# A change to a kernel

A Trainium2 kernel in Tile for eight cores. Each change is traced through the code before it is run; then its result is given, and at the end why.

## The inputs

From the reference program:

~~~python
D_MODEL = 1024
BATCH = 1
SEQ = 256
DEPTH = 2
HEAD_DIM = 64
EPS = 1e-6
WIN_Q_HEADS = 6
WIN_KV_HEADS = 2
WIN_GROUP = WIN_Q_HEADS // WIN_KV_HEADS
WINDOW = 128
WIN_BLOCK = WINDOW
DIFF_HEADS = 4
DIFF_QK_DIM = HEAD_DIM // 2
DIFF_V_DIM = HEAD_DIM
Q_BLOCK = 128
DN_HEADS = 6
DN_DK = HEAD_DIM
DN_DV = HEAD_DIM
DN_CHUNK = 64
CONV_W = 5
WIN_WIDTH = WIN_Q_HEADS * HEAD_DIM
DIFF_WIDTH = DIFF_HEADS * DIFF_V_DIM
DN_WIDTH = DN_HEADS * DN_DV
MIX_WIDTH = WIN_WIDTH + DIFF_WIDTH + DN_WIDTH
IN_SPLITS = (
    WIN_Q_HEADS * HEAD_DIM,
    WIN_KV_HEADS * HEAD_DIM,
    WIN_KV_HEADS * HEAD_DIM,
    DIFF_HEADS * 2 * DIFF_QK_DIM,
    DIFF_HEADS * 2 * DIFF_QK_DIM,
    DIFF_HEADS * DIFF_V_DIM,
    DN_HEADS * (2 * DN_DK + DN_DV),
    DN_HEADS * DN_DV,
    2 * DN_HEADS,
    2 * DN_HEADS,
)
MIX_IN = sum(IN_SPLITS)
D_FF = 2752
kernel_name = 'hybrid_parallel_head_encoder'
~~~

The reference program's inputs, by name, type and shape, before any split over the cores:

~~~text
x: bfloat16 [1, 256, 1024]
ln_ffn1: bfloat16 [2, 1024]
ffn1_w_in: bfloat16 [2, 1024, 5504]
ffn1_w_out: bfloat16 [2, 2752, 1024]
ln_mix: bfloat16 [2, 1024]
w_mix_in: bfloat16 [2, 1024, 2968]
conv_w: bfloat16 [2, 5, 1152]
sink_logits: bfloat16 [2, 6]
diff_lambda: bfloat16 [2, 4, 32]
diff_norm_g: bfloat16 [2, 64]
dn_A_log: bfloat16 [2, 2, 6]
dn_dt_bias: bfloat16 [2, 2, 6]
dn_norm_g: bfloat16 [2, 64]
w_mix_out: bfloat16 [2, 1024, 1024]
ln_ffn2: bfloat16 [2, 1024]
ffn2_w_in: bfloat16 [2, 1024, 5504]
ffn2_w_out: bfloat16 [2, 2752, 1024]
ln_final: bfloat16 [1024]
~~~

## The kernel

This version passes the check below. Parts that the changes do not touch are left out, as marked.

~~~python
import math
import numpy as np
import concourse.bass as bass
from concourse import dve_ops, mybir
ALU = mybir.AluOpType
AF = mybir.ActivationFunctionType
AX = mybir.AxisListType
BF = mybir.dt.bfloat16
F32 = mybir.dt.float32
F16 = mybir.dt.float16
G = [list(range(8))]
EIGHT = ("core_a", "core_b", "hbm")
NEG = -1.0e30
EPS = 1e-6
HC = (115, 115, 114)
def input_shard_spec():
    return {
        "ffn1_w_out": (None, None, EIGHT),
        "ffn2_w_out": (None, None, EIGHT),
        "w_mix_in": (None, EIGHT, None),
        "w_mix_out": (None, None, EIGHT),
    }
# ... lines 23 to 41 left out
def kernel(tc, ins, outs):
    nc = tc.nc
    V, S, PE, P, SY = nc.vector, nc.scalar, nc.tensor, nc.gpsimd, nc.sync
# ... lines 45 to 47 left out
    def table(name, arr):
        arr = arr.reshape(arr.shape[0], -1)
        tabs[name] = nc.inline_tensor(np.ascontiguousarray(arr), name=name)
        return tabs[name]
# ... lines 52 to 57 left out
    NOSYNC = mybir.DependencyInfo(mybir.DependencyClass.Sync, mybir.DependencyReason.DATA)
    with (
        tc.sbuf_pool(name="cst", bufs=1) as cst,
        tc.sbuf_pool(name="wts", bufs=1) as wts,
        tc.sbuf_pool(name="rcv", bufs=1) as rcv,
        tc.sbuf_pool(name="wk", bufs=2) as wk,
        tc.sbuf_pool(name="w1", bufs=1) as w1p,
        tc.psum_pool(name="ps", bufs=8) as psp,
    ):
        idf = cst.tile([128, 128], F32, name="idf")
        S.dma_start(out=idf[:], in_=t_id[:, :])
        tri = cst.tile([128, 2, 128], BF, name="tri")
        S.dma_start(out=tri[:].rearrange("p a b -> p (a b)"), in_=t_tri[:, :])
        gr = cst.tile([13, 128], BF, name="gr")
        S.dma_start(out=gr[0:8], in_=ins["ln_ffn1"][0, :].rearrange("(c p) -> c p", p=128))
        S.preload_act_table_set("natural_log_exp_and_others")
        pid = SY.snap(SY.partition_id())
        hd = SY.snap(pid % 6)
        dh = SY.snap(pid // 2)
        zw = cst.tile([128, 512], BF, name="zw")
        V.memset(zw[:], 0.0)
        def warm(n, dep=None, w=512):
            wb_ = psp.tile([128, 512], F32, name="bank")
            for _ in range(n):
                i = PE.matmul(wb_[:, 0:w], lhsT=zw[:, 0:128], rhs=zw[:, 0:w], start=True, stop=True)
                if dep is not None:
                    tc.add_manual_dep(i.ins, dep.ins.name, NOSYNC, reason="order")
        def order(i, dep):
            tc.add_manual_dep(i.ins, dep.ins.name, NOSYNC, reason="order")
            return i
        def bank():
            return psp.tile([128, 512], F32, name="bank")
        pid_a = P.snap(P.partition_id())
        hd_a = P.snap(pid_a % 6)
        def cload(name, tab, shape, dt=BF, dep=None, pool=cst, eng=SY):
            t = pool.tile(shape, dt, name=name)
            flat = t[:] if len(shape) == 2 else t[:].rearrange(
                {3: "p a b -> p (a b)", 4: "p a b c -> p (a b c)", 5: "p a b c d -> p (a b c d)"}[len(shape)])
            i = eng.dma_start(out=flat, in_=tab[:, :])
            if dep is not None:
                tc.add_manual_dep(i.ins, dep.ins.name, NOSYNC, reason="pace")
            return t
        def load_rows():
            cr = cst.tile([10, 192], BF, name="cr")
            P.dma_start(out=cr[:].rearrange("a (s c) -> a s c", s=3),
                         in_=ins["conv_w"][:].rearrange("l t (s c) -> (l t) s c", s=3)[:, :, bass.ds(hd_a * 64, 64)])
            sr = cst.tile([1, 266], BF, name="sr")
# ... lines 105 to 108 left out
            nr = cst.tile([4, 64], BF, name="nr")
# ... lines 110 to 116 left out
        xt = [w1p.tile([128, 1024], BF, name=f"zm{h}") for h in range(2)]
        for h in range(2):
            SY.dma_start(out=xt[h][:], in_=x[0, h * 128 : (h + 1) * 128, :])
        cr, nr, sr = load_rows()
        wi, wo = {}, {}
        def load_wi(name, l, dep=None):
            t = wts.tile([128, 8, 688], BF, name=f"wi_{name}")
            w = ins[f"{name}_w_in"]
            for k in range(2):
                for c in range(0, 8, 2):
                    i = SY.dma_start(
                        out=t[:, c : c + 2, k * 344 : (k + 1) * 344],
                        in_=w[l, c * 128 : (c + 2) * 128, bass.ds(pid * 344 + k * 2752, 344)].rearrange(
# ... lines 130 to 132 left out
                    if dep is not None:
                        tc.add_manual_dep(i.ins, dep.ins.name, NOSYNC, reason="pace")
            wi[name, l] = t
        def load_wo(name, l, dep=None):
            t = wts.tile([115, 8, 3, 128], BF, name=f"wo_{name}")
            w = ins[f"{name}_w_out"][l].rearrange("(r h) f -> r h f", r=8)
            ii = []
            ii.append(SY.dma_start(out=t[:, :, 0:2, :].rearrange("p r c f -> p r (c f)"),
                                   in_=w[:, 0:230, :].rearrange("r (p c) f -> p r (c f)", c=2)))
            ii.append(SY.dma_start(out=t[0:114, :, 2, :], in_=w[:, 230:344, :].rearrange("r p f -> p r f")))
            if dep is not None:
                for i in ii:
                    tc.add_manual_dep(i.ins, dep.ins.name, NOSYNC, reason="pace")
            wo[name, l] = t
# ... lines 147 to 149 left out
        def load_wm(l, dep=None):
            t = w1p.tile([128, 2968], BF, name="wmraw")
            for a, b in ((1408, 2968), (0, 1408)):
                i = SY.dma_start(out=t[:, a:b], in_=ins["w_mix_in"][l][:, a:b])
                if dep is not None:
                    tc.add_manual_dep(i.ins, dep.ins.name, NOSYNC, reason="pace")
            wmraw[l] = t
        def pack_wm(l, part, engs):
            src = wmraw[l]
            if l not in wpk:
                wpk[l] = (w1p.tile([128, 8, 132], BF, name="wpka"), w1p.tile([128, 8, 512], BF, name="wpkb"))
            pk = wpk[l][part]
            n = [0]
            def cp(o, i):
                e = engs[n[0] % len(engs)]
                n[0] += 1
                (e.copy if e is S else e.tensor_copy)(o, i)
            def six(off, base):
                cp(pk[:, 0:6, off : off + 64], src[:, base : base + 384].rearrange("p (r c) -> p r c", c=64))
                cp(pk[:, 6:8, off : off + 64], src[:, base : base + 128].rearrange("p (r c) -> p r c", c=64))
            def kv(off, base):
                for a, b, s in ((0, 3, 0), (3, 6, 1), (6, 8, 0)):
                    cp(pk[:, a:b, off : off + 64],
                       src[:, base + 64 * s : base + 64 * s + 64].unsqueeze(1).broadcast_to([128, b - a, 64]))
            def pair(off, base):
                cp(pk[:, :, off : off + 64].rearrange("p (a b) c -> p a b c", b=2),
                   src[:, base : base + 256].rearrange("p (a c) -> p a c", c=64).unsqueeze(2).broadcast_to([128, 4, 2, 64]))
            if part == 0:
                six(0, 1408)
                six(64, 1792)
                for a, b in ((0, 6), (6, 8)):
                    (P if engs[0] is P else V).tensor_scalar(out=pk[:, a:b, 128:130], in0=src[:, 2944:2956].rearrange("p (j r) -> p r j", j=2)[:, 0 : b - a],
                                    scalar1=-1.0, scalar2=None, op0=ALU.mult)
                    cp(pk[:, a:b, 130:132], src[:, 2956:2968].rearrange("p (j r) -> p r j", j=2)[:, 0 : b - a])
            else:
                six(0, 2176)
                six(64, 2560)
# ... lines 187 to 192 left out
        def send_wm(l, part):
            send((wma if part == 0 else wmb)[l][:], wpk[l][part][:], rearrange="R p S f -> S p R f")
        wmo = {}
        def load_wmo(l, dep=None):
            a = wts.tile([128, 6, 128], BF, name=f"wmoa{l}")
            b = wts.tile([64, 4, 128], BF, name=f"wmob{l}")
            w = ins["w_mix_out"][l]
            ii = [
                SY.dma_start(out=a[0:64], in_=w[0:384].rearrange("(r p) f -> p r f", p=64)),
                SY.dma_start(out=a[64:128], in_=w[640:1024].rearrange("(r p) f -> p r f", p=64)),
                SY.dma_start(out=b[:], in_=w[384:640].rearrange("(r p) f -> p r f", p=64)),
            ]
            if dep is not None:
                for i in ii:
                    tc.add_manual_dep(i.ins, dep.ins.name, NOSYNC, reason="pace")
# ... lines 208 to 211 left out
        xo = cst.tile([128, 2, 128], BF, name="xo")
        SY.dma_start(out=xo[:], in_=x[0, :, bass.ds(pid * 128, 128)].rearrange("(h p) d -> p h d", p=128))
        def paced(dep, **kw):
            i = SY.dma_start(**kw)
            if dep is not None:
                tc.add_manual_dep(i.ins, dep.ins.name, NOSYNC, reason="pace")
        gcol = {}
        gall = cst.tile([128, 13], F32, name="gall")
        ghalf = cst.tile([128, 13], F32, name="ghalf")
        gfin = cst.tile([128, 128], BF, name="gfin")
        prm = {}
        def lam_init(l):
            return 0.8 - 0.6 * math.exp(-0.3 * l)
        def load_prm():
# ... lines 226 to 230 left out
            pall = cst.tile([128, 330], F32, name="pall")
# ... lines 232 to 234 left out
            sm = cst.tile([128, 2, 14], F32, name="sm")
            V.memset(sm[:, :, 10:12], 0.0)
            V.tensor_copy(sm[:, :, 12:14], pall[:, 68:72].rearrange("p (l j) -> p l j", l=2))
            S.activation(sm[:, :, 1:3], pall[:, 64:68].rearrange("p (l j) -> p l j", l=2), AF.Exp)
            dl = pall[:, 74:330].rearrange("p (a b) -> p a b", b=32)
            pr = cst.tile([128, 4, 32], F32, name="pr")
            V.tensor_tensor(out=pr[:], in0=dl[:, 0::2, :], in1=dl[:, 1::2, :], op=ALU.mult)
            V.reduce_sum(sm[:, :, 8:10], pr[:].rearrange("p (l m) b -> p l m b", l=2), axis=AX.X)
            for l in range(2):
                dq = cst.tile([128, 5, 128], BF, name=f"dgq{l}")
                dv = cst.tile([64, 5, 64], BF, name=f"dgv{l}")
                for t in range(5):
                    sc = pall[:, 5 * l + t : 5 * l + t + 1]
                    if l == 0:
                        S.activation(dq[:, t, :], idb[:], AF.Copy, scale=sc)
                    else:
                        P.tensor_scalar(out=dq[:, t, :], in0=idb[:], scalar1=sc, scalar2=None, op0=ALU.mult)
                for t in range(5):
                    sc = pall[0:64, 16 + 5 * l + t : 17 + 5 * l + t]
                    if l == 0:
                        S.activation(dv[:, t, :], idb[0:64, 0:64], AF.Copy, scale=sc)
                    else:
                        P.tensor_scalar(out=dv[:, t, :], in0=idb[0:64, 0:64], scalar1=sc, scalar2=None, op0=ALU.mult)
                prm[l] = dict(dq=dq, dv=dv, sm=sm[:, l])
# ... lines 259 to 263 left out
            V.tensor_scalar(out=sm[:, :, 1:3], in0=sm[:, :, 1:3], scalar1=-1.0, scalar2=None, op0=ALU.mult)
            S.activation(sm[:, :, 8:10], sm[:, :, 8:10], AF.Exp)
            V.tensor_tensor(out=sm[:, :, 7:8], in0=sm[:, :, 9:10], in1=sm[:, :, 8:9], op=ALU.subtract)
            for l in range(2):
                V.tensor_scalar(out=sm[:, l, 7:8], in0=sm[:, l, 7:8], scalar1=-lam_init(l), scalar2=None, op0=ALU.add)
        idb = cst.tile([128, 128], BF, name="idb")
        V.tensor_copy(idb[:], idf[:])
        idh = cst.tile([128, 128], F16, name="idh")
        x0id = cst.tile([128, 1, 2, 128], F16, name="x0id")
        ura = cst.tile([128, 2, 3, 128], BF, name="ura")
        urb = cst.tile([128, 2, 2, 128], BF, name="urb")
        mk = cst.tile([128, 2, 3, 128], BF, name="mk")
        bo = cst.tile([128, 128], BF, name="bo")
        def late_consts():
# ... lines 278 to 283 left out
            for b in range(2):
                V.tensor_copy(urb[:, :, b, :], tri[:])
                V.tensor_scalar(out=mk[:, :, 2 * b, :], in0=tri[:], scalar1=-1.0, scalar2=-NEG, op0=ALU.add, op1=ALU.mult)
            V.memset(bo[:], 0.0)
            V.memset(bo[0:64, 0:64], 1.0)
            V.memset(bo[64:128, 64:128], 1.0)
        onef = cst.tile([128, 128], F32, name="onef")
        V.memset(onef[:], 1.0)
        oneb = cst.tile([128, 128], BF, name="oneb")
        V.memset(oneb[:], 1.0)
        epsc = cst.tile([128, 1], F32, name="epsc")
        V.memset(epsc[:], EPS)
        qkb = cst.tile([128, 1], F32, name="qkb")
        V.memset(qkb[0:64, :], math.log(0.125))
        V.memset(qkb[64:128, :], 0.0)
        biast = cst.tile([128, 772], F32, name="biast")
        per = biast[:, 768:770]
        ra, rx, rs, ro, rd, rxt = {}, {}, {}, {}, {}, {}
        rf = {}
        bufs = []
        for h in range(2):
            t = rcv.tile([115, 8, 3, 128], BF, name=f"ra{h}")
            bufs += [t[:]]
            for l in range(2):
                for n in ("ffn1", "ffn2"):
                    ra[n, l, h] = t
        for l in range(2):
            for ni, n in enumerate(("mix", "ffn2", "nxt")):
                for h in range(2):
                    if n == "nxt" and l == 1:
                        rx[n, l, h] = rcv.tile([128, 8, 128], BF, name=f"rx_{n}{l}{h}")
                        rf[h] = rcv.tile([128, 8, 1], F32, name=f"rf{h}")
                        bufs += [rx[n, l, h][:], rf[h][:]]
                        continue
                    par = (3 * l + ni) % 2
                    if (par, h) not in rxt:
                        rxt[par, h] = rcv.tile([128, 8, 128], BF, name=f"rx{par}{h}")
                        bufs += [rxt[par, h][:]]
                    rx[n, l, h] = rxt[par, h]
                    rs[n, l, h] = rcv.tile([8, 128], BF, name=f"rs_{n}{l}{h}")
                    bufs += [rs[n, l, h][:]]
            for h in range(2):
                ro[l, h] = rcv.tile([128, 8, 128], BF, name=f"ro{l}{h}")
                bufs += [ro[l, h][:]]
            rd[l] = rcv.tile([64, 8, 128], BF, name=f"rd{l}")
            wma[l] = rcv.tile([128, 8, 132], BF, name=f"wma{l}")
            wmb[l] = rcv.tile([128, 8, 512], BF, name=f"wmb{l}")
            bufs += [rd[l][:], wma[l][:], wmb[l][:]]
        nsem = 62
        with tc.collective(replica_groups=G, shared_outs=bufs, sems=nsem) as cc:
            sem_i = [0]
            def send(dst, src, repeat=None, rearrange=None):
                s = cc.sems[sem_i[0]]
                sem_i[0] += 1
                kw = dict(repeat=repeat) if repeat else dict(rearrange=rearrange)
                inc = cc.remote_dma_broadcast_einops(dst, src, remote_sem=s, **kw)
                cc.wait_inc(s, inc, acquire=[dst])
# ... lines 341 to 344 left out
            g0 = cst.tile([128, 8], F32, name="g0")
            V.tensor_copy(g0[:], b[:, 0:8])
            rstd0 = []
            for h in range(2):
# ... lines 349 to 355 left out
                junk = w1p.tile([128, 1024], BF, name="sw")
                ssc = cst.tile([128, 1], F32, name=f"ssc{h}")
                S.activation(junk[:], xt[h][:], AF.Square, accum_out=ssc[:])
                dg = cst.tile([128, 128], F32, name=f"dg{h}")
# ... lines 360 to 362 left out
                r = wk.tile([128, 128], F32, name="rstd")
                S.activation(r[:], b[:, 0:128], AF.Ln, scale=1.0 / 1024, bias=epsc[:])
                S.activation(r[:], r[:], AF.Exp, scale=-0.5)
                rstd0.append(r)
            warm(3)
            xres = [cst.tile([128, 128], F32, name=f"xres{h}") for h in range(2)]
            gx = [cst.tile([128, 128], F32, name=f"gx{h}") for h in range(2)]
            def own_slices():
# ... lines 371 to 373 left out
                V.tensor_scalar(out=ghalf[:], in0=gall[:], scalar1=0.5, scalar2=None, op0=ALU.mult)
                for key, j in ((("ffn1", 1), 8), (("mix", 0), 9), (("mix", 1), 10), (("ffn2", 0), 11), (("ffn2", 1), 12)):
                    gcol[key] = (gall[:, j : j + 1], ghalf[:, j : j + 1])
                b = bank()
                for h in range(2):
                    PE.matmul(b[:, h * 128 : (h + 1) * 128], lhsT=xo[:, h, :], rhs=idb[:], start=True, stop=True)
                for h in range(2):
                    V.tensor_copy(xres[h][:], b[:, h * 128 : (h + 1) * 128])
                    scale_gx(h, ("mix", 0))
            rs_i = [None]
            def rstd_row(key, dep):
                b = bank()
                order(PE.matmul(b[:, 0:128], lhsT=oneb[0:8, :], rhs=rs[key][:], start=True, stop=True), dep)
                r = wk.tile([128, 128], F32, name="rstd")
                S.activation(r[:], b[:, 0:128], AF.Ln, scale=1.0 / 1024, bias=epsc[:])
                rs_i[0] = S.activation(r[:], r[:], AF.Exp, scale=-0.5)
                return r
            def silu(dst, src, shape, tag, dep=None, mul=V):
                p_, f_ = shape
                c = wk.tile([128, f_], F32, name=f"sc{tag}")
                e = wk.tile([128, f_], F32, name=f"se{tag}")
                i = V.tensor_scalar(out=c[0:p_, :], in0=src, scalar1=-80.0, scalar2=None, op0=ALU.max)
                if dep is not None:
                    order(i, dep)
                S.activation(e[0:p_, :], c[0:p_, :], AF.Exp, scale=-1.0)
                S.activation(e[0:p_, :], e[0:p_, :], AF.Ln, bias=1.0)
                j = S.activation(e[0:p_, :], e[0:p_, :], AF.Exp, scale=-1.0)
                mul.tensor_tensor(out=dst, in0=c[0:p_, :], in1=e[0:p_, :], op=ALU.mult)
                return i, j
            def publish(h, b_ap, factor, key, gk):
                V.scalar_tensor_tensor(out=xres[h][:], in0=b_ap, scalar=float(factor), in1=xres[h][:], op0=ALU.mult, op1=ALU.add)
                xg = wk.tile([128, 128], BF, name="xg")
                V.scalar_tensor_tensor(out=xg[:], in0=b_ap, scalar=gcol[gk][1 if factor == 0.5 else 0],
                                       in1=gx[h][:], op0=ALU.mult, op1=ALU.add)
                send(rx[key + (h,)][:], xg[:], repeat="R p t -> S p R t")
                sq = wk.tile([128, 128], BF, name="sq")
                V.tensor_tensor(out=sq[:], in0=xres[h][:], in1=xres[h][:], op=ALU.mult)
                def fin(dep=None):
                    b2 = bank()
                    i = PE.matmul(b2[0:1, 0:128], lhsT=oneb[:, 0:1], rhs=sq[:], start=True, stop=True)
                    if dep is not None:
                        order(i, dep)
                    ssm[0] = i
                    s1 = wk.tile([1, 128], BF, name="s1")
                    S.copy(s1[:], b2[0:1, 0:128])
                    send(rs[key + (h,)][:], s1[:], repeat="R p t -> S (R p) t")
                pend.append(fin)
            pend, ssm = [], [None]
            def flush(dep=None):
                while pend:
                    pend.pop(0)(dep)
            def scale_gx(h, gk):
                S.activation(gx[h][:], xres[h][:], AF.Copy, scale=gcol[gk][0])
            def ffn(name, l, rhs, rstds, kin, key, gk, last=False, gnext=None, mid=None):
                w = wi[name, l]
                first = None
                rstds = rstds or {}
                r1, late_ = [], None
                for h in range(2):
                    act = wk.tile([115, 3, 128], BF, name="act")
                    for grp in ((0,), (1,), (2,)):
                        n = len(grp)
                        m = HC[grp[0]]
                        b = bank()
                        bv = b[:].rearrange("p (c g t) -> p c g t", c=2, g=2)
                        for ci, c in enumerate(grp):
                            for gu in range(2):
                                base, step = gu * 344 + (c if c < 2 else 230), 2 if c < 2 else 1
                                for k in range(8):
                                    i = PE.matmul(bv[0:m, ci, gu, :], lhsT=w[:, k, base : base + step * (m - 1) + 1 : step],
                                                  rhs=rhs[h][:, k, :], start=(k == 0), stop=(k == 7))
                                    first = first or i
                                if kin is not None and h == 0:
                                    if (c, gu) == (0, 0):
                                        rstds[0] = rstd_row(kin + (0,), i)
                                    if (c, gu) == ((1, 0) if kin[0] == "ffn2" else (2, 0)):
                                        rstds[1] = rstd_row(kin + (1,), i)
                                        r1 = [rs_i[0]]
                        flush(i)
                        g = wk.tile([115, 128], F32, name="fg", bufs=3)
                        i1 = V.custom_op(dve_ops.TENSOR_MUL_SAT, out=g[0:m], in0=b[0:m, 0:128], in1=rstds[h][0:m], s0=3.0e38, s1=-80.0)
                        e = wk.tile([115, 128], F32, name="fe", bufs=3)
                        j = S.activation(e[0:m], g[0:m], AF.Exp, scale=-1.0)
                        if r1 and r1[0] is not None:
                            order(j, r1[0])
                            r1 = [None]
                        if late_ is not None:
                            late_(i1)
                        S.activation(e[0:m], e[0:m], AF.Ln, bias=1.0)
                        S.activation(e[0:m], e[0:m], AF.Exp, scale=-1.0)
                        u = wk.tile([115, 128], F32, name="fu", bufs=3)
                        V.tensor_tensor(out=u[0:m], in0=b[0:m, 128:256], in1=rstds[h][0:m], op=ALU.mult)
                        V.tensor_tensor(out=u[0:m], in0=u[0:m], in1=g[0:m], op=ALU.mult)
                        def late_(dep, act=act, u=u, e=e, m=m, c=grp[0], h=h):
                            i2 = V.tensor_tensor(out=act[0:m, c, :], in0=u[0:m], in1=e[0:m], op=ALU.mult)
                            if dep is not None:
                                order(i2, dep)
                            send(ra[name, l, h][0:m, :, c : c + 1, :], act[0:m, c : c + 1, :], repeat="R p c t -> S p R c t")
                late_(None)
                if mid is not None:
                    mid(i)
                wt = wo[name, l]
                ob_ = [bank(), bank()]
                def outmm(h, cs):
                    for c in cs:
                        for r in range(8):
                            a, ww = ra[name, l, h][0 : HC[c], r, c, :], wt[0 : HC[c], r, c, :]
                            o = PE.matmul(ob_[h][:, 0:128], lhsT=a if last else ww, rhs=ww if last else a,
                                          start=(c == 0 and r == 0), stop=(c == 2 and r == 7))
                    return o
                outmm(0, (0, 1, 2))
                warm(2, outmm(1, (0, 1)), 256)
                for h in range(2):
# ... lines 487 to 489 left out
                    if last:
                        xn = wk.tile([128, 128], F32, name="xn")
                        V.scalar_tensor_tensor(out=xn[:], in0=b[:, 0:128], scalar=0.5, in1=xresT[h][:], op0=ALU.mult, op1=ALU.add)
                        fs = wk.tile([128, 128], BF, name="fs")
                        V.tensor_tensor(out=fs[:], in0=xn[:], in1=gfin[:], op=ALU.mult)
                        send(rx[key + (h,)][:], fs[:], repeat="R p t -> S p R t")
                        sqj = wk.tile([128, 128], BF, name="sq")
                        fss_ = wk.tile([128, 1], F32, name="fsp")
                        S.activation(sqj[:], xn[:], AF.Square, accum_out=fss_[:])
                        send(rf[h][:], fss_[:], repeat="R p t -> S p R t")
                    else:
                        publish(h, b[:, 0:128], 0.5, key, gk)
                        if h == 0:
                            flush()
                        if gnext is not None:
                            scale_gx(h, gnext)
                return first
            def mixer(l, key, gk, gnext, on_conv):
                sm, dgq, dgv = prm[l]["sm"], prm[l]["dq"], prm[l]["dv"]
                wa_, w = wma[l], wmb[l]
                kin = ("mix", l)
                st = {}
                def proj(o, wt, h, lo, dep=None):
                    for k in range(8):
                        i = PE.matmul(o, lhsT=wt[:, k, lo : lo + 128], rhs=rx[kin + (h,)][:, k, :], start=(k == 0), stop=(k == 7))
                        if dep is not None and k == 0:
                            order(i, dep)
                    return i
                def headnorm(src, n, tag):
                    sq = w1p.tile([64, n], BF, name=f"hsq{tag}")
                    i = S.activation(sq[:], src, AF.Square)
                    b = bank()
                    PE.matmul(b[0:64, 0:n], lhsT=oneb[0:64, 0:64], rhs=sq[:], start=True, stop=True)
                    r = w1p.tile([64, n], F32, name=f"hr{tag}")
                    S.activation(r[:], b[0:64, 0:n], AF.Ln, scale=1.0 / 64, bias=epsc[0:64])
                    S.activation(r[:], r[:], AF.Exp, scale=-0.5)
                    return r, i
                rst = w1p.tile([128, 2, 132], F32, name="rstm")
                rr = rst[:, :, 0:128]
                owin = w1p.tile([64, 2, 128], BF, name="owin")
                odn = w1p.tile([128, 2, 128], BF, name="odn")
                bt = w1p.tile([128, 2, 2, 2], F32, name="bt")
                def halves(ap):
                    return ap.rearrange("p (a b) -> p a b", a=2)
                def main():
                    xq = w1p.tile([128, 260], BF, name="xq")
                    V.memset(xq[:, 0:2], 0.0)
                    V.memset(xq[:, 258:260], 0.0)
                    t4 = w1p.tile([128, 2, 4], F32, name="t4")
# ... lines 539 to 563 left out
                    n4 = w1p.tile([128, 2, 4], F32, name="n4")
# ... lines 565 to 567 left out
                    sp = w1p.tile([128, 2, 4], F32, name="sp")
                    V.scalar_tensor_tensor(out=sp[:], in0=t4[:], scalar=0.0, in1=n4[:], op0=ALU.max, op1=ALU.add)
                    gg = w1p.tile([128, 2, 2], F32, name="gg")
                    V.tensor_tensor(out=gg[:], in0=sp[:, :, 2:4], in1=sm[:, 1:3].unsqueeze(1).broadcast_to([128, 2, 2]), op=ALU.mult)
                    ghl = w1p.tile([128, 2, 2, 2], BF, name="ghl")
                    V.tensor_copy(ghl[:, 0], gg[:])
                    V.tensor_tensor(out=ghl[:, 1], in0=gg[:], in1=ghl[:, 0], op=ALU.subtract)
                    sqk = w1p.tile([128, 256], F32, name="sqk")
                    st["silu"] = silu(sqk[:], cq[:, 0:256], (128, 256), "a")
                    S.activation(bt[:, 0], sp[:, :, 0:2], AF.Exp, scale=-1.0)
                    bhl = w1p.tile([128, 2, 2, 2], BF, name="bhl")
# ... lines 579 to 590 left out
                    ngc = w1p.tile([128, 4], F32, name="ngc")
# ... lines 592 to 619 left out
                    s2 = w1p.tile([128, 256], BF, name="s2")
# ... lines 621 to 625 left out
                    rn = w1p.tile([128, 256], F32, name="rn")
# ... lines 627 to 629 left out
                    for d in range(2):
                        dt_ = w1p.tile([128, 3, 128], F16, name=f"dec{d}")
# ... lines 632 to 636 left out
                    for d in range(2):
                        t_ = w1p.tile([128, 3, 128], F16, name=f"decb{d}")
# ... lines 639 to 643 left out
                    kt = w1p.tile([64, 256], F16, name="kt")
                    V.tensor_tensor(out=kt[:], in0=sqk[64:128, :], in1=rn[64:128, :], op=ALU.mult)
                    XY = [bank(), bank()]
# ... lines 647 to 658 left out
                    for d in range(2):
                        t_ = w1p.tile([128, 3, 128], F16, name=f"nt{d}")
# ... lines 661 to 663 left out
                        m_ = w1p.tile([128, 3, 2, 128], F16, name=f"ntm{d}")
# ... lines 665 to 667 left out
                    for d in range(2):
                        u = w1p.tile([128, 2, 128], F16, name=f"ut{d}")
# ... lines 670 to 676 left out
                    def mul(o, lhsT, rhs, acc=False):
                        for m in range(2):
                            i = PE.matmul(o[:, m * 128 : (m + 1) * 128], lhsT=lhsT if lhsT is idh_ else lhsT[:, m, :],
                                          rhs=rhs if rhs is idh_ else rhs[:, m, :], start=not acc, stop=True, skip_group_check=acc)
                        return i
                    def evac(eng, name, src, n=2, pool=None):
                        t_ = (pool or wk).tile([128, n, 128], F16, name=name)
                        (eng.copy if eng is S else eng.tensor_copy)(t_[:].rearrange("p m i -> p (m i)"), src)
                        return t_
                    idh_ = idh[:]
                    D2 = range(2)
                    E = (V, S)
# ... lines 689 to 695 left out
                    Z = [evac(E[d], f"z{d}", b[d][:, 0:256]) for d in D2]
# ... lines 697 to 723 left out
                    T = []
# ... lines 725 to 729 left out
                    T = [evac(E[d], f"xy{d}", XY[d][:], 4) for d in D2]
                    yield 1
                    for j in (1, 2):
                        X, Y = [T[d][:, 0:2] for d in D2], [T[d][:, 2:4] for d in D2]
# ... lines 734 to 763 left out
                        if j == 1:
                            T = [evac(E[d], f"xy{d}", XY[d][:], 4) for d in D2]
                        else:
                            Y = [evac(E[d], f"yt{d}", y_[d]) for d in D2]
# ... lines 768 to 770 left out
                    for d in range(2):
                        b = bank()
                        i = PE.matmul(b[:, 0:64], lhsT=Y[d][:, 0, :], rhs=vb[:, d, d, :], start=True, stop=True)
                        u = w1p.tile([128, 64], BF, name=f"uw{d}")
# ... lines 775 to 777 left out
                    for d in range(2):
                        b = bank()
                        i = PE.matmul(b[:, 0:64], lhsT=nt[d][:, 1, :], rhs=uw[d][:], start=True, stop=True)
                        u = w1p.tile([128, 64], BF, name=f"rv{d}")
# ... lines 782 to 788 left out
                    for d in range(2):
                        b = bank()
                        i = PE.matmul(b[:, 0:64], lhsT=Y[d][:, 1, :], rhs=rv[d][:], start=True, stop=True)
                        u = w1p.tile([128, 64], BF, name=f"un{d}")
# ... lines 793 to 801 left out
                    oz = w1p.tile([64, 256], F32, name="oz")
# ... lines 803 to 806 left out
                def fill():
                    pv = bank()
                    xv = w1p.tile([64, 260], BF, name="xv")
                    zc = w1p.tile([64, 256], F32, name="zc")
# ... lines 811 to 816 left out
                    aq = w1p.tile([128, 256], BF, name="aq")
                    ak = w1p.tile([128, 256], BF, name="ak")
# ... lines 819 to 827 left out
                    def at(lev, i):
                        order(i, zm[lev])
                    zg = w1p.tile([64, 256], F32, name="zg")
                    silu(zg[:], zc[:], (64, 256), "a", zm[0])
                    st["zg"] = zg
                    tv = w1p.tile([128, 2, 128], BF, name="tvv")
# ... lines 834 to 836 left out
                    qt = w1p.tile([64, 256], F16, name="qt")
# ... lines 838 to 845 left out
                    vv = w1p.tile([128, 128], F32, name="vv")
                    silu(vv[:], cv[:, 0:128], (128, 128), "b", mul=P)
                    vb = w1p.tile([128, 2, 2, 64], BF, name="vb")
# ... lines 849 to 851 left out
                    qs = w1p.tile([128, 128], BF, name="qs")
# ... lines 853 to 856 left out
                    dsm = w1p.tile([128, 8], F32, name="dsm")
# ... lines 858 to 860 left out
                    sd = w1p.tile([128, 2, 256], F32, name="zm0")
                    pe = w1p.tile([128, 2, 256], BF, name="pe")
# ... lines 863 to 877 left out
                    for d in range(2):
                        t_ = w1p.tile([128, 3, 128], F16, name=f"pt{d}")
# ... lines 880 to 887 left out
                    wsm = w1p.tile([128, 8], F32, name="wsm")
                    sw = w1p.tile([128, 2, 256], F32, name="zm1")
# ... lines 890 to 894 left out
                    for k in range(8):
                        (PE.matmul(b[:, 0:128], lhsT=rx[kin + (1,)][:, k, :], rhs=w[:, k, 384:512], start=(k == 0), stop=(k == 7)))
                    S.activation(tv[:, 1, :], b[:, 0:128], AF.Copy, scale=rst[:, 1, 128:129])
                    yield
                    V.reciprocal(dsm[:, 4:6], dsm[:, 2:4])
                    V.tensor_tensor(out=dsm[:, 5:6], in0=dsm[:, 5:6], in1=sm[:, 7:8], op=ALU.mult)
                    dd = w1p.tile([128, 2, 128], F16, name="dd")
# ... lines 902 to 904 left out
                    pw = w1p.tile([128, 2, 256], BF, name="pw")
                    for q in range(2):
                        S.activation(pw[:, q, :], sw[:, q, :], AF.Exp, scale=-1.0, bias=wsm[:, q : q + 1], accum_out=wsm[:, 2 + q : 3 + q])
                    S.activation(wsm[:, 4:6], wsm[:, 0:2], AF.Exp, bias=sm[:, 0:1])
                    b = bank()
                    for t in range(2):
                        for m in range(2):
                            (PE.matmul(b[:, t * 128 : (t + 1) * 128], lhsT=pe[:, m, t * 128 : (t + 1) * 128], rhs=dd[:, m, :], start=(m == 0), stop=(m == 1)))
                    pdt = w1p.tile([128, 256], BF, name="pdt")
                    S.copy(pdt[:], b[:, 0:256])
                    yield
                    V.tensor_tensor(out=wsm[:, 2:4], in0=wsm[:, 2:4], in1=wsm[:, 4:6], op=ALU.add)
                    V.reciprocal(wsm[:, 6:8], wsm[:, 2:4])
                    dw = w1p.tile([128, 2, 128], F16, name="dw")
# ... lines 919 to 925 left out
                    dsend = w1p.tile([64, 128], BF, name="dsend")
                    dsi = V.scalar_tensor_tensor(out=dsend[:], in0=bo_[0:64, 0:128], scalar=sm[0:64, 5:6], in1=r[:], op0=ALU.mult, op1=ALU.mult)
                    order(dsi, st["rv"])
                    send(rd[l][:], dsend[:], repeat="R p t -> S p R t")
                    b = bank()
                    for t in range(2):
                        for q in range(2):
                            order(PE.matmul(b[:, t * 256 + q * 128 : t * 256 + (q + 1) * 128], lhsT=pw[:, q, t * 128 : (t + 1) * 128], rhs=dw[:, q, :], start=True, stop=True), st["unm"])
                    pwt = w1p.tile([128, 2, 256], BF, name="pwt")
                    S.copy(pwt[:].rearrange("p t q -> p (t q)"), b[:])
                    yield
                    b = bank()
                    for t in range(2):
                        order(PE.matmul(b[0:64, 0:256], lhsT=tv[:, t, 0:64], rhs=pwt[:, t, :], start=(t == 0), stop=(t == 1)), st["last"])
                    order(V.tensor_copy(owin[:].rearrange("p a b -> p (a b)"), b[0:64, 0:256]), st["un"])
                    for h in range(2):
                        send(ro[l, h][0:64], owin[:, h, :], repeat="R p t -> S p R t")
# ... lines 943 to 951 left out
                wa, wb = wmo[l]
                bb = [bank(), bank()]
                for h in range(2):
                    for d in range(4):
                        i = PE.matmul(bb[h][:, 0:128], lhsT=wb[:, d, :], rhs=rd[l][:, 2 * d + h, :], start=(d == 0), stop=False)
                warm(4, dep=i)
                for h in range(2):
                    for r_ in range(6):
                        i = PE.matmul(bb[h][:, 0:128], lhsT=wa[:, r_, :], rhs=ro[l, h][:, r_, :], start=False, stop=(r_ == 5))
                warm(1, dep=i)
                for h in range(2):
                    publish(h, bb[h][:, 0:128], 1.0, key, gk)
                    flush()
                    warm(1 + h, ssm[0])
                for h in range(2):
                    scale_gx(h, gnext) if gnext is not None else None
                if l == 0:
                    send_wm(1, 0)
                    send_wm(1, 1)
            def mid0(i):
                own_slices()
            late = {}
            def conv0(dep):
                late["lv"] = cload("lv", t_lv, [128, 3, 128], dep=dep)
                paced(dep, out=biast[:], in_=t_bias[bass.ds(pid * 128, 128), :])
                load_wmo(0, dep)
                load_wi("ffn2", 0, dep)
                load_wo("ffn2", 0, dep)
                load_wm(1, dep)
                load_wi("ffn1", 1, dep)
                load_wo("ffn1", 1, dep)
                load_wmo(1, dep)
                paced(dep, out=gfin[:], in_=ins["ln_final"][bass.ds(pid * 128, 128)].unsqueeze(0).broadcast_to([128, 128]))
            def conv1(dep):
                load_wi("ffn2", 1, dep)
                load_wo("ffn2", 1, dep)
            pack_wm(0, 0, [V])
            send_wm(0, 0)
# ... lines 990 to 992 left out
            late_consts()
            ffn("ffn1", 0, xg0, dict(enumerate(rstd0)), None, ("mix", 0), ("mix", 0), gnext=("ffn2", 0), mid=mid0)
            mixer(0, ("ffn2", 0), ("ffn2", 0), ("ffn1", 1), conv0)
            ffn("ffn2", 0, [rx["ffn2", 0, h] for h in range(2)], None, ("ffn2", 0),
                ("nxt", 0), ("ffn1", 1), gnext=("mix", 1))
            ffn("ffn1", 1, [rx["nxt", 0, h] for h in range(2)], None, ("nxt", 0),
                ("mix", 1), ("mix", 1), gnext=("ffn2", 1))
            mixer(1, ("ffn2", 1), ("ffn2", 1), None, conv1)
            xresT = []
            def mid_last(i):
                b = bank()
                for h in range(2):
                    order(PE.matmul(b[:, h * 128 : (h + 1) * 128], lhsT=xres[h][:], rhs=idf[:], start=True, stop=True), i)
                for h in range(2):
                    t_ = cst.tile([128, 128], F32, name=f"xresT{h}")
                    V.tensor_copy(t_[:], b[:, h * 128 : (h + 1) * 128])
                    xresT.append(t_)
            ffn("ffn2", 1, [rx["ffn2", 1, h] for h in range(2)], None, ("ffn2", 1),
                ("nxt", 1), None, last=True, mid=mid_last)
            for h in range(2):
                fr = rx["nxt", 1, h]
                ss = wk.tile([128, 1], F32, name="fss")
                V.reduce_sum(ss[:], rf[h][:].rearrange("p r o -> p (r o)"), axis=AX.X)
                S.activation(ss[:], ss[:], AF.Ln, scale=1.0 / 1024, bias=epsc[:])
                S.activation(ss[:], ss[:], AF.Exp, scale=-0.5)
                fo = wk.tile([128, 8, 128], BF, name="fo")
                V.tensor_scalar(out=fo[:], in0=fr[:], scalar1=ss[:], scalar2=None, op0=ALU.mult)
                SY.dma_start(out=out[0, h * 128 : (h + 1) * 128, :], in_=fo[:].rearrange("p r d -> p (r d)"))
            assert sem_i[0] == nsem, sem_i[0]
~~~

## The check

Each version is built for the chip and then run in the instruction-level simulator with its race detector on. The run must end, and the outputs must be finite and agree with the reference within bounds. A version can fail by a data race, a semaphore race, a deadlock, NaN or inf, wrong values, a read of memory that it has not written, or a refusal by the build. The simulator fills memory that was never written with NaN and refuses most reads of bytes that still belong to an earlier tile. Tile gives a tile its slot at its first write; tiles of one tag take their slots in the order in which the code first writes them, while other ready work may be reordered; a deadlock over slots is found when the kernel is built. The race detector takes semaphore waits and drains, with what follows from them, as order. Queue order serves between TensorE's matmuls and transposes, except in the row-tile case below; on another engine it does not order a compute instruction's write after an earlier compute instruction's read, whatever the distance. It also counts as data races, when nothing orders them, two engines on one PSUM bank and 32-partition quadrant, reads included; two matmuls from different row tiles of one tiling mode into one bank and quadrant; and two Pool instructions in which different Q7 cores both read or both write the same 16 partitions, the cores being counted from each operand's start partition. A wait on an engine's compute instruction covers its earlier compute instructions. Most reads of SBUF or PSUM bytes last written under another tensor's name are refused, padding included.

## Change 1, to the kernel above

~~~diff
--- before.py
+++ after.py
@@ -12,7 +12,7 @@
 EIGHT = ("core_a", "core_b", "hbm")
 NEG = -1.0e30
 EPS = 1e-6
-HC = (115, 115, 114)
+HC = (128, 128, 88)
 def input_shard_spec():
     return {
         "ffn1_w_out": (None, None, EIGHT),
@@ -134,12 +134,12 @@
                         tc.add_manual_dep(i.ins, dep.ins.name, NOSYNC, reason="pace")
             wi[name, l] = t
         def load_wo(name, l, dep=None):
-            t = wts.tile([115, 8, 3, 128], BF, name=f"wo_{name}")
+            t = wts.tile([128, 8, 3, 128], BF, name=f"wo_{name}")
             w = ins[f"{name}_w_out"][l].rearrange("(r h) f -> r h f", r=8)
             ii = []
             ii.append(SY.dma_start(out=t[:, :, 0:2, :].rearrange("p r c f -> p r (c f)"),
-                                   in_=w[:, 0:230, :].rearrange("r (p c) f -> p r (c f)", c=2)))
-            ii.append(SY.dma_start(out=t[0:114, :, 2, :], in_=w[:, 230:344, :].rearrange("r p f -> p r f")))
+                                   in_=w[:, 0:256, :].rearrange("r (p c) f -> p r (c f)", c=2)))
+            ii.append(SY.dma_start(out=t[0:88, :, 2, :], in_=w[:, 256:344, :].rearrange("r p f -> p r f")))
             if dep is not None:
                 for i in ii:
                     tc.add_manual_dep(i.ins, dep.ins.name, NOSYNC, reason="pace")
@@ -302,7 +302,7 @@
         rf = {}
         bufs = []
         for h in range(2):
-            t = rcv.tile([115, 8, 3, 128], BF, name=f"ra{h}")
+            t = rcv.tile([128, 8, 3, 128], BF, name=f"ra{h}")
             bufs += [t[:]]
             for l in range(2):
                 for n in ("ffn1", "ffn2"):
@@ -400,14 +400,19 @@
                 j = S.activation(e[0:p_, :], e[0:p_, :], AF.Exp, scale=-1.0)
                 mul.tensor_tensor(out=dst, in0=c[0:p_, :], in1=e[0:p_, :], op=ALU.mult)
                 return i, j
-            def publish(h, b_ap, factor, key, gk):
-                V.scalar_tensor_tensor(out=xres[h][:], in0=b_ap, scalar=float(factor), in1=xres[h][:], op0=ALU.mult, op1=ALU.add)
+            def publish(h, b_ap, factor, key, gk, later=None):
                 xg = wk.tile([128, 128], BF, name="xg")
-                V.scalar_tensor_tensor(out=xg[:], in0=b_ap, scalar=gcol[gk][1 if factor == 0.5 else 0],
-                                       in1=gx[h][:], op0=ALU.mult, op1=ALU.add)
+                i = V.scalar_tensor_tensor(out=xg[:], in0=b_ap, scalar=gcol[gk][1 if factor == 0.5 else 0],
+                                           in1=gx[h][:], op0=ALU.mult, op1=ALU.add)
                 send(rx[key + (h,)][:], xg[:], repeat="R p t -> S p R t")
                 sq = wk.tile([128, 128], BF, name="sq")
-                V.tensor_tensor(out=sq[:], in0=xres[h][:], in1=xres[h][:], op=ALU.mult)
+                def res(dep):
+                    order(V.scalar_tensor_tensor(out=xres[h][:], in0=b_ap, scalar=float(factor), in1=xres[h][:], op0=ALU.mult, op1=ALU.add), dep)
+                    V.tensor_tensor(out=sq[:], in0=xres[h][:], in1=xres[h][:], op=ALU.mult)
+                if later is None:
+                    res(i)
+                else:
+                    later.append((res, i))
                 def fin(dep=None):
                     b2 = bank()
                     i = PE.matmul(b2[0:1, 0:128], lhsT=oneb[:, 0:1], rhs=sq[:], start=True, stop=True)
@@ -430,46 +435,47 @@
                 rstds = rstds or {}
                 r1, late_ = [], None
                 for h in range(2):
-                    act = wk.tile([115, 3, 128], BF, name="act")
+                    act = wk.tile([128, 3, 128], BF, name="act")
                     for grp in ((0,), (1,), (2,)):
                         n = len(grp)
                         m = HC[grp[0]]
-                        b = bank()
-                        bv = b[:].rearrange("p (c g t) -> p c g t", c=2, g=2)
-                        for ci, c in enumerate(grp):
-                            for gu in range(2):
-                                base, step = gu * 344 + (c if c < 2 else 230), 2 if c < 2 else 1
-                                for k in range(8):
-                                    i = PE.matmul(bv[0:m, ci, gu, :], lhsT=w[:, k, base : base + step * (m - 1) + 1 : step],
-                                                  rhs=rhs[h][:, k, :], start=(k == 0), stop=(k == 7))
-                                    first = first or i
-                                if kin is not None and h == 0:
-                                    if (c, gu) == (0, 0):
-                                        rstds[0] = rstd_row(kin + (0,), i)
-                                    if (c, gu) == ((1, 0) if kin[0] == "ffn2" else (2, 0)):
-                                        rstds[1] = rstd_row(kin + (1,), i)
-                                        r1 = [rs_i[0]]
+                        c = grp[0]
+                        b = [bank(), bank()]
+                        for gu in range(2):
+                            base, step = gu * 344 + (c if c < 2 else 256), 2 if c < 2 else 1
+                            for k in range(8):
+                                i = PE.matmul(b[gu][0:m, 0:128], lhsT=w[:, k, base : base + step * (m - 1) + 1 : step],
+                                              rhs=rhs[h][:, k, :], start=(k == 0), stop=(k == 7))
+                                first = first or i
+                            if kin is not None and h == 0:
+                                if (c, gu) == (0, 0):
+                                    rstds[0] = rstd_row(kin + (0,), i)
+                                if (c, gu) == ((1, 0) if kin[0] == "ffn2" else (2, 0)):
+                                    rstds[1] = rstd_row(kin + (1,), i)
+                                    r1 = [rs_i[0]]
                         flush(i)
-                        g = wk.tile([115, 128], F32, name="fg", bufs=3)
-                        i1 = V.custom_op(dve_ops.TENSOR_MUL_SAT, out=g[0:m], in0=b[0:m, 0:128], in1=rstds[h][0:m], s0=3.0e38, s1=-80.0)
-                        e = wk.tile([115, 128], F32, name="fe", bufs=3)
+                        g = wk.tile([128, 128], F32, name="fg", bufs=3)
+                        i1 = V.custom_op(dve_ops.TENSOR_MUL_SAT, out=g[0:m], in0=b[0][0:m, 0:128], in1=rstds[h][0:m], s0=3.0e38, s1=-80.0)
+                        e = wk.tile([128, 128], F32, name="fe", bufs=3)
                         j = S.activation(e[0:m], g[0:m], AF.Exp, scale=-1.0)
                         if r1 and r1[0] is not None:
                             order(j, r1[0])
                             r1 = [None]
                         if late_ is not None:
-                            late_(i1)
+                            late_(i1, j)
                         S.activation(e[0:m], e[0:m], AF.Ln, bias=1.0)
-                        S.activation(e[0:m], e[0:m], AF.Exp, scale=-1.0)
-                        u = wk.tile([115, 128], F32, name="fu", bufs=3)
-                        V.tensor_tensor(out=u[0:m], in0=b[0:m, 128:256], in1=rstds[h][0:m], op=ALU.mult)
+                        u = wk.tile([128, 128], F32, name="fu", bufs=3)
+                        V.tensor_tensor(out=u[0:m], in0=b[1][0:m, 0:128], in1=rstds[h][0:m], op=ALU.mult)
                         V.tensor_tensor(out=u[0:m], in0=u[0:m], in1=g[0:m], op=ALU.mult)
-                        def late_(dep, act=act, u=u, e=e, m=m, c=grp[0], h=h):
+                        def late_(dep, jd, act=act, u=u, e=e, m=m, c=grp[0], h=h):
+                            i3 = S.activation(e[0:m], e[0:m], AF.Exp, scale=-1.0)
+                            if jd is not None:
+                                order(i3, jd)
                             i2 = V.tensor_tensor(out=act[0:m, c, :], in0=u[0:m], in1=e[0:m], op=ALU.mult)
                             if dep is not None:
                                 order(i2, dep)
                             send(ra[name, l, h][0:m, :, c : c + 1, :], act[0:m, c : c + 1, :], repeat="R p c t -> S p R c t")
-                late_(None)
+                late_(None, None)
                 if mid is not None:
                     mid(i)
                 wt = wo[name, l]
@@ -959,8 +965,11 @@
                     for r_ in range(6):
                         i = PE.matmul(bb[h][:, 0:128], lhsT=wa[:, r_, :], rhs=ro[l, h][:, r_, :], start=False, stop=(r_ == 5))
                 warm(1, dep=i)
-                for h in range(2):
-                    publish(h, bb[h][:, 0:128], 1.0, key, gk)
+                later = []
+                for h in range(2):
+                    publish(h, bb[h][:, 0:128], 1.0, key, gk, later)
+                for h in range(2):
+                    later[h][0](later[1][1])
                     flush()
                     warm(1 + h, ssm[0])
                 for h in range(2):
~~~

### Trace

1. The hunks, in order.
 - `HC` becomes (128, 128, 88). It sets row counts for `act`, `fg`, `fe`, `fu`, `ra` and `wo`.
 - `load_wo`: the tile grows from 115 to 128 partitions, and the row split moves from 230 to 256.
 - `ra{h}` grows from 115 to 128 partitions.
 - `publish`: `xg` is computed first. The update of `xres` and the write of `sq` move into `res(dep)`, which runs at once or is appended to `later`.
 - `ffn`: two PSUM tiles `b[0]`, `b[1]` per group replace one. The third ScalarE `Exp` moves into `late_`, which gains `jd`.
 - `mixer` tail: both `publish` calls run first; then a loop calls `later[h][0]`, `flush()` and `warm`.

2. Row split. 128+128+88 = 344. For c=0, gu=0: base 0, step 2, the slice `0:255:2` has 128 columns, 0 to 254. For c=1 the columns are 1 to 255. For c=2, base 256, step 1, m=88: columns 256 to 343. With gu=1, c=2: base 600, last 687, inside the 688 of `wi`. In `load_wo`, `w[:, 0:256, :]` with c=2 puts row 2p+c at partition p, and rows 256 to 343 go to `t[0:88, :, 2, :]`. The two numberings agree.

3. Do partitions 88 to 127 of column 2 in `wo` and `ra` get read unwritten? `outmm` slices both operands with `0 : HC[c]`, which is 0:88 for c=2, and the send writes `ra[...][0:m]` with m=88. `act` is sent as `act[0:m, c : c + 1, :]` after its write of those rows. The unwritten bytes stay unread.

4. Space. A tile's bytes per partition do not change (for `ra`, 8·3·128·2 = 6144), and fewer partitions reserve those bytes on all 128 anyway. There is no SBUF growth.

5. PSUM in `ffn`. Gate goes to `b[0][0:m, 0:128]` and up to `b[1]`, one accumulation group per bank, `start` at k=0. The Trainium skill's PSUM page says that `first_mm` clears the bank's bits over the quadrants written, so separate banks cannot clear each other. K=128 and K=88 both exceed 64 rows, so all of `outmm` uses the full-height array. A group holds two banks, with one more for `rstd_row` and one for a flush, out of 8. `b[0]` is freed after `TENSOR_MUL_SAT`, `b[1]` after the first `fu` multiply; neither is held by `late_`. VectorE reading `b[0]` while TensorE fills `b[1]` touches different banks. VectorE takes one PSUM input in each: `rstds` and `g` are in SBUF.

6. The moved `Exp`. Group 0 computes `fe` through `Ln`; `late_` of group 0 is called in group 1 with (`i1`, `j`) of group 1. `i3` is ordered after that `j`, and `i2` after `i1`. Two `fe`, `fg` and `fu` tiles are live at most, with `bufs=3`. Could this be a cycle? `j` of group 1 needs only its own `g` and possibly the `rstd` Exp, neither of which needs `i3`. The last call `late_(None, None)` skips both orders. Still six `ra` sends per `ffn`. The chain runs forward only.

7. `publish` with `later=None`, as `ffn` calls it. `res(i)` runs before `pend.append(fin)`, so `sq` has its write in the trace before `fin` can read it. `gx` was scaled earlier, and `xg` does not need the new `xres`. The dependency of the residual on the `xg` instruction is forward on VectorE. No difference in value.

8. The mixer tail by hand. `later = []`.
 - First loop, h=0: `xg0` written and sent, tile object `sq0` created, `later = [(res0, i0)]`, `pend.append(fin0)`.
 - First loop, h=1: `xg1` sent, `sq1` created, `later = [(res0, i0), (res1, i1)]`, `pend.append(fin1)`. No flush comes between, so `pend` ends with `fin0, fin1`.
 - Second loop, h=0: `later[0][0](later[1][1])` runs `res0`, ordered after `i1`; it writes `xres[0]` and `sq0`. Then `flush()`.

9. How many closures does that `flush()` run? Its body is `while pend: pend.pop(0)(dep)`, which empties the list. `fin0` runs: its matmul reads `sq0`, written by `res0`. Then `fin1` runs in the same call: `PE.matmul(b2[0:1, 0:128], lhsT=oneb[:, 0:1], rhs=sq[:], ...)` with `sq` being `sq1`. The only write of `sq1` is `V.tensor_tensor(out=sq[:], ...)` in `res1`, called on the next trip, h=1. So the matmul that reads `sq1` is issued before any write to that tile.

10. Can something close it? Dependencies follow the traced accesses: a read traced before the write makes the later write wait for the read, not the reverse. A tile has its slot at its first write, and `sq1` has had none, so its bytes are unwritten or belong to an earlier `sq` of the two-slot tag. `order` in `fin` adds nothing, because `dep` is None. On h=1, `res1` then writes `sq1`, and `flush()` finds `pend` empty, so the correct squares are never summed. The `s1` row sent for half 1 would come from foreign or NaN bytes. This happens in both mixers, on every core and every schedule.

11. Other counts. Per mixer tail there are still two `xg` and two `s1` sends, so `sem_i` still meets `nsem = 62`. Only the order in which sends take semaphores changes, equally on all cores. `warm(1 + h, ssm[0])` takes `fin1`'s matmul on both trips, which is harmless.

12. Parts of `ffn` and `load_wi` are left out; they do not touch `sq`. The row split, the two banks and the moved `Exp` hold. The certain fault is the matmul of `fin1` reading `sq1` before `res1` writes it. The forecast is a refused read of a tile with no write, met ahead of any NaN or wrong value it would produce.

Verdict before the run: it reads memory that it has not written, or goes out of bounds (chance of passing: 3 in 100).

### Result

The version read memory that it had not written, or went out of bounds.

~~~text
concourse.bass_interp.WorkerFailure: Worker process crashed during simulation: 1 (exit code 1), 2 (exit code 1), 3 (exit code 1), 4 (exit code 1), 5 (exit code 1), 6 (exit code 1), 8 (exit code 1)
Worker 1 raised RuntimeError: Attempt to read data for sbuf tensor sq_1373 (id: 225) accessed memory that's potentially conflicting with
- sq_634 (line 408, id: 110)
(The other workers' errors are in this exception's `raised`, and on stderr.)
~~~

## Trying a fix

Step 9 already found this fault. The refused `sq_1373` is likely half 1's tile, read by `fin1` in the first-trip `flush()`; `sq_634` (line 408, id 110) is the earlier owner of its bytes. Each trip must run only its own `fin`; `ffn` runs `res` immediately.

~~~diff
--- before.py
+++ after.py
@@ -971,5 +971,5 @@
                 for h in range(2):
                     later[h][0](later[1][1])
-                    flush()
+                    pend.pop(0)(None)
                     warm(1 + h, ssm[0])
                 for h in range(2):
~~~

Trip 0 writes `sq0` and runs `fin0`; trip 1 writes `sq1` and runs `fin1`, so both reads follow their writes. The count of 62 sends is unchanged. The repair needs `pend` empty before the first `publish`; the left-out mixer lines likely flush the predecessor's closure, because the mixer needs that sum. A fault in the new banks or the moved `Exp` may have been hidden, but none is visible. Chance of passing: 86 in 100.

The patched version passed the check.

The run confirms that each `fin` now reads written squares; the patched version was not run on a chip. It cures the fault and gives up nothing of the change. "Each trip must run only its own `fin`" is too strong: two `res` calls before one `flush()` would also do. That `pend` is empty on entry was a guess at left-out lines, and "needs" overstates it for the tail: a leftover closure would delay each `fin` by one pop and leave `fin1` to the first `flush(i)` of the next `ffn`, which comes before that `ffn` reads half 1's row. The leftover's own sum would, however, be sent only in the tail, after the mixer that needs it.

## Why change 1 failed

The deciding rule is program order in the code, with the check's rule on foreign bytes: a later write never supplies an earlier read. Before the change `publish` wrote `sq` before it appended `fin`, so a flush of the whole queue was safe. A chip would be harmed too: by the code, the matmul would sum stale bytes into the second half's `rs` row and give a wrong `rstd` (not run).

The trace in hindsight. The forecast was right, by the true cause, and steps 9 and 10 decided it; both hold. Recounted: 128+128+88 = 344; the last column for c=2, gu=1 is 687; `ra` takes 6144 bytes per partition; two sends of `xg` and two of `s1` per mixer tail. A count in step 1 slips: the moved `Exp` is the group's second `Exp` and its third ScalarE instruction. The result settles that the read is refused ahead of any NaN, as step 12 forecast. The patched version keeps the row split, the two banks, the moved `Exp` and the whole of the new `publish`, which bears out steps 2 to 7 as far as a simulator run can. No second fault showed. Step 12 says that the left-out parts of `ffn` and `load_wi` do not touch `sq`, which the printed code cannot show; the cause does not rest on it.

To carry over. When a change defers a tile's write into a closure while its reader sits in a separate queue, run both queues by hand and check that a flush which empties the whole queue cannot reach a reader whose writer has not yet run.
